# A change to a kernel

A Trainium2 kernel in raw Bass. Each change is traced through the code before it is run; then its result is given, and at the end why.

## The inputs

From the reference program:

~~~python
D_MODEL = 1024
BATCH = 1
SEQ = 1024
DEPTH = 2
GRID_W = 64
CTX_LEN = 256
N_EVEN = (DEPTH + 1) // 2
N_ODD = DEPTH // 2
D_FF = -(-(8 * D_MODEL) // (3 * 256)) * 256
NORM_EPS = 1e-6
D_HY = D_MODEL // 2
HY_ORDER = 2
HY_SHORT = 3
HY_EMB = 33
HY_BANDS = (HY_EMB - 1) // 2
HY_FILTER_ORDER = 64
HY_FAST_DECAY = 0.3
HY_SLOW_DECAY = 1.5
HY_TARGET = 1e-2
MLA_HEADS = 8
MLA_NOPE = 64
MLA_ROPE = 32
MLA_V = 64
MLA_Q_RANK = 384
MLA_KV_RANK = 256
MLA_SCALE = (MLA_NOPE + MLA_ROPE) ** -0.5
ROPE_AXIS = MLA_ROPE // 2
ROPE_BASE = 10000.0
Q_BLOCK = 128
EVEN_IN = (HY_ORDER + 1) * D_HY + MLA_Q_RANK + MLA_KV_RANK + MLA_ROPE
EVEN_MIX = D_HY + MLA_HEADS * MLA_V
D_RNN = 1280
RG_BLOCKS = 10
RG_BW = D_RNN // RG_BLOCKS
RG_CONV = 4
RG_C = 8.0
kernel_name = 'hybrid_hyena_mla_rglru_flow_block'
~~~

The reference program's inputs, by name, type and shape:

~~~text
x: float32 [1, 1024, 1024]
c: float32 [1, 1024]
ctx: float32 [1, 256, 1024]
c_ctx: float32 [1024]
ada_w: float32 [2, 1024, 6144]
ada_b: float32 [2, 6144]
norm1_g: float32 [2, 1024]
norm2_g: float32 [2, 1024]
ffn_w_in: float32 [2, 1024, 5632]
ffn_w_out: float32 [2, 2816, 1024]
ev_w_in: float32 [1, 1024, 2208]
hy_short_w: float32 [1, 3, 1536]
hy_short_b: float32 [1, 1536]
hy_w1: float32 [1, 33, 64]
hy_b1: float32 [1, 64]
hy_w2: float32 [1, 64, 64]
hy_b2: float32 [1, 64]
hy_w3: float32 [1, 64, 1024]
hy_freq: float32 [1, 64]
hy_bias: float32 [1, 2, 512]
mla_q_norm_g: float32 [1, 384]
mla_w_uq: float32 [1, 384, 768]
mla_kv_norm_g: float32 [1, 256]
mla_w_ukv: float32 [1, 256, 1024]
mla_qk_g_q: float32 [1, 96]
mla_qk_g_k: float32 [1, 96]
ev_w_out: float32 [1, 1024, 1024]
rg_w_in: float32 [1, 1024, 2560]
rg_conv_w: float32 [1, 4, 1280]
rg_conv_b: float32 [1, 1280]
rg_w_a: float32 [1, 2, 10, 128, 128]
rg_b_a: float32 [1, 2, 1280]
rg_w_x: float32 [1, 2, 10, 128, 128]
rg_b_x: float32 [1, 2, 1280]
rg_lambda: float32 [1, 2, 1280]
rg_w_out: float32 [1, 1280, 1024]
~~~

## The kernel

This version passes the check below. Parts that the changes do not touch are left out, as marked.

~~~python
import math
from contextlib import ExitStack, contextmanager
import numpy as np
import concourse.bass as bass
from concourse import mybir
F32 = mybir.dt.float32
F32R = mybir.dt.float32r
ACT = mybir.ActivationFunctionType
ALU = mybir.AluOpType
AX_X = mybir.AxisListType.X
P = 128
D = 1024
KT = D // P
LAT, CTX = 1024, 256
T = LAT + CTX
NT = T // P
EPS = 1e-6
# ... lines 18 to 21 left out
D_HY = 512
CT = D_HY // P
Q_RANK, KV_RANK, ROPE = 384, 256, 32
NOPE, VD, HEADS = 64, 64, 8
QD = NOPE + ROPE
LT = (Q_RANK + KV_RANK) // P
# ... lines 28 to 51 left out
SS0 = 2000
WS = KT * P
W0 = SS0 + T
S0 = W0 + 2 * WS
X0 = S0 + 4 * WS
H0 = X0 + KT * T
# ... lines 58 to 87 left out
        self.eng, self.sem, self.n, self.extra = eng, sem, 0, 0
# ... lines 89 to 97 left out
        before = self.n
# ... lines 99 to 111 left out
class Kernel:
    def __init__(self, nc, ctx, dram):
        self.nc, self.ctx, self.d, self.placed, self.past = nc, ctx, dram, {}, []
        self.bank = ctx.enter_context(nc.psum_tensor("bank", [P, 8, BANK], F32))
        self.acc = [self.bank[:, 3 * s:3 * s + 3, :].rearrange("p b n -> p (b n)") for s in range(2)]
        self.w = [self.at(f"w_raw{s}", W0 + s * WS, [P, WS]) for s in range(2)]
        self.w_hi = [self.at(f"w_hi{s}", S0 + 2 * s * WS, [P, WS], F32R) for s in range(2)]
        self.w_lo = [self.at(f"w_lo{s}", S0 + (2 * s + 1) * WS, [P, WS], F32R) for s in range(2)]
        self.x = self.at("x", X0, [P, KT, T])
        self.h_pair = self.at("h_pair", H0, [P, 2, KT, T], F32R)
        self.h_hi, self.h_lo = self.h_pair[:, 0], self.h_pair[:, 1]
        self.ss = self.at("ss", SS0, [P, T])
        self.c = c = {name: self.at("c_" + name, at, [P, n]) for name, (at, n) in CONSTS.items()}
        self.ident, self.ones, self.mods, self.coef = c["ident"], c["ones"], c["mods"], c["coef"]
# ... lines 126 to 135 left out
        self.acc_free = [self.sem(f"sums_read{s}") for s in range(2)]
        self.stat_full, self.ms_ready, self.sd_ready = self.sem("stat_full"), self.sem("ms_ready"), self.sem("sd_ready")
        self.rstd_ready, self.bc_full, self.rr_ready = self.sem("rstd_ready"), self.sem("bc_full"), self.sem("rr_ready")
        self.xr_ready, self.h_ready = self.sem("xr_ready"), self.sem("h_ready")
        self.x_stored = self.sem("x_stored")
        self.x_new, self.sq_ready, self.ss_done = self.sem("x_new"), self.sem("sq_ready"), self.sem("ss_done")
# ... lines 142 to 147 stand in the diff
        assert X0 + 9664 + NT * ROPE <= H0
        self.hy_z = self.at("h_z", R0, [P, CT, T])
        self.hy_gate = self.at("h_gate", H0, [P, CT, T])
        self.hy_spec = self.at("h_spec", H0 + 5120, [P, 14, D_HY])
        self.hy_tf = self.at("h_tf", H0 + 12288, [P, TAB])
        self.hy_landed, self.hy_spec_in, self.hy_gate_in = self.sem("y_landed"), self.sem("y_spec_in"), self.sem("y_gate_in")
        home = {"hi": (8, 9, 0, 1, 4, 5, 6, 7), "lo": (2, 3, 10, 11, 12, 13, 14, 15)}
        self.ev_hi, self.ev_lo = ([self.at(f"ev_{part}{kk}", H0 + n * T, [P, T], F32R) for kk, n in enumerate(home[part])]
                                  for part in ("hi", "lo"))
        self.ev_z_hi, self.ev_z_lo, self.ev_z_ctx = self.sem("ev_z_hi"), self.sem("ev_z_ready"), self.sem("ev_z_ctx")
        self.zt_full, self.zt_read = self.sem("y_ztf"), self.sem("y_ztr")
        CH = D_HY // 2
        self.hy_in, self.hy_gates = (self.hy_gate, self.hy_z), (self.hy_z, self.hy_gate)
        self.hy_zt = [[self.at(f"h_zt{o}{h}", at, [P, M_LAT, CH]) for h, at in enumerate(places)]
                      for o, places in enumerate(((R0, H0 + 17792), (X0 + 7168, H0 + 18304)))]
        self.hy_xh = [[self.at(f"h_xh{o}{h}", at, [P, 12, CH]) for h, at in enumerate(places)]
                      for o, places in enumerate(((SS0, H0 + 14720), (X0, X0 + 14 * CH)))]
        self.hy_bt = [[self.at(f"h_bt{o}{h}", at, [P, 10, CH]) for h, at in enumerate(places)]
                      for o, places in enumerate(((R0 + 2048, R0 + 2048), (S0, H0 + 14720)))]
# ... lines 167 to 172 stand in the diff
            self.placed[key] = self.nc.alloc_sbuf_tensor_at(name, shape, dt, offset=BASE + 4 * word)
        return self.placed[key]
    def sem(self, name):
        return self.ctx.enter_context(self.nc.semaphore(name))
    def stage_sem(self, name):
        made = self.nc.alloc_semaphore(name=name)
        self.past.append(made)
        return made
# ... lines 181 to 197 left out
def full(use):
    return use + 2
def split_hi(k, e, s, pair, sem, count):
    e.wait_ge(k.w_full[s], pair * 16 + 16)
    e.wait_ge(sem, count)
    e.activation(k.w_hi[s][:, :], k.w[s][:, :], ACT.Copy).then_inc(k.split_hi[s], 1)
# ... lines 204 to 207 left out
def product(k, e, s, out, kt, rhs, tokens, at=0, stride=P, first=True, last=True, ready=None, base=0):
    for kk in range(kt):
        if ready:
            e.wait_ge(ready, base + kk + 1)
        hi, lo = rhs(kk)
# ... lines 213 to 220 left out
def first_pair(k, e, pair, use, rhs, tokens, base):
# ... lines 222 to 224 left out
    for kk, s in FIRST_ORDER:
        if s == 0:
            e.wait_ge(k.hi_ready, base + kk + 1)
        hi, lo = rhs(kk)
# ... lines 229 to 244 left out
def spare(k, e, count, bank=0):
# ... lines 246 to 250 left out
class Norm:
    def __init__(self, k, n, ss=None, rr_at=R0 + T):
        self.ss = ss or k.ss
# ... lines 254 to 284 left out
    def invert(self, k, e):
        t = self.tiles
        e.wait_ge(k.stat_full, self.n + 1)
        e.tensor_scalar(k.stat[:, 0:t], k.bank[:, 6, 0:t], 1.0 / D, EPS, ALU.mult, ALU.add).then_inc(k.ms_ready, 1)
        e.wait_ge(k.sd_ready, self.n + 1)
        e.reciprocal(k.rstd[:, 0:t], k.stat[:, 0:t]).then_inc(k.rstd_ready, 1)
    def apply(self, k, e):
        def low(kk):
            e.wait_ge(k.hi_ready, self.h_base + kk + 1)
            for who, a, b in self.people:
                ins = e.scalar_tensor_tensor(
                    out=k.h_lo[:, kk, a:b], in0=self.xr[:, kk % 2, a:b], scalar=k.coef_b(self.n, who, kk),
                    in1=k.h_hi[:, kk, a:b].bitcast(F32), op0=ALU.add, op1=ALU.subtract)
            ins.then_inc(k.h_ready, 1)
        for kk in range(KT):
# ... lines 300 to 316 left out
    def invert_root(self, k, e):
        t, n = self.tiles, self.n
        e.wait_ge(k.ms_ready, n + 1)
        e.activation(k.stat[:, 0:t], k.stat[:, 0:t], ACT.Sqrt).then_inc(k.sd_ready, 1)
    def copy_spread(self, k, e):
        for c, (c0, m) in enumerate(self.chunks):
            e.wait_ge(k.bc_full, self.bcs + c + 1)
            e.activation(self.rr[:, c0:c0 + m], k.bank[:, 7 - c % 2, 0:m], ACT.Copy).then_inc(k.rr_ready, 1)
    def modulate(self, k, e):
        n = self.n
        for kk in range(KT):
# ... lines 328 to 331 left out
ADA_FIRST = 2 * KT
ADA_EARLY = 48 - ADA_FIRST
EARLY_BUFS = 4
EARLY_COLUMN_STEPS = 6
class Stream:
    def __init__(self, k):
# ... lines 338 to 340 left out
        self.sums, self.read, self.columns = (k.sem(f"ada_{n}") for n in ("sums", "read", "columns"))
# ... lines 342 to 352 left out
    def products(self, k, e, n):
# ... lines 354 to 356 left out
        if n >= 2:
            e.wait_ge(self.read, n - 1)
        for half in range(2):
# ... lines 360 to 363 left out
        mm.then_inc(self.sums, 1)
    def turn(self, k, e, n):
        e.wait_ge(self.read, n + 1)
        e.matmul(self.turned(k, n), self.row[n % 2][:, :], k.c["pick"][:, :], start=True, stop=True).then_inc(self.columns, 1)
    def copy(self, k, e, n):
        e.wait_ge(self.sums, n + 1)
        if n >= 2:
            e.wait_ge(self.columns, n - 1)
        e.activation(self.row[n % 2][:, :], self.sums_of(k, n), ACT.Copy).then_inc(self.read, 1)
    def scales(self, k, e, steps, n):
        mods = k.mods[:, :].rearrange("p (m w) -> p m w", w=2)
        gain = k.gains[:, n * KT:(n + 1) * KT]
        for who in range(2):
            shift = mods[:, 24 * n:24 * n + 8, who]
            scale = mods[:, 24 * n + 8:24 * n + 16, who]
# ... lines 379 to 381 left out
    def first_columns(self, k, e, steps):
        part = k.mods[:, :].rearrange("p (m w) -> p m w", w=2)[:, 0:ADA_FIRST, :]
        bias = k.ada_b[:, 0:ADA_FIRST].unsqueeze(2).to_broadcast([P, ADA_FIRST, 2])
        steps(e.tensor_tensor(part, part, bias, ALU.add))
        self.scales(k, e, steps, 0)
    def early_columns(self, k, e, steps):
# ... lines 388 to 390 left out
        bias = k.ada_b[:, ADA_FIRST:48].unsqueeze(2).to_broadcast([P, ADA_EARLY, 2])
# ... lines 392 to 394 left out
        steps = Steps(e, self.column_steps)
        steps.n = EARLY_COLUMN_STEPS
# ... lines 397 to 402 left out
        for n, who, at in ((2, 0, 0), (2, 1, 0), (3, 0, 24)):
# ... lines 404 to 407 left out
def butterfly_lat(e, steps, x, y, t):
    def add(o, a, b, lag=0):
# ... lines 410 to 413 left out
        steps(e.scalar_tensor_tensor(out=o, in0=a, scalar=c, in1=b, op0=ALU.mult, op1=op), lag)
    def scale(o, a, c, lag=0):
# ... lines 416 to 446 left out
    steps(e.scalar_tensor_tensor(out=y[:, 1], in0=x[:, 1], scalar=-0.5, in1=x[:, 0], op0=ALU.mult, op1=ALU.add))
# ... lines 448 to 471 left out
def prologue(k):
# ... lines 473 to 479 left out
    sq = k.at("sq_first", R0, [P, KT, T])
    ss = k.at("ss_first", R0 + KT * T, [P, T])
# ... lines 482 to 498 left out
    with nc.Block() as block:
        @block.sync
        def _(e):
# ... lines 502 to 509 left out
            e.dma_start(k.c["pick"][:, :], d["pick"]).then_inc(vectors_landed, 16)
            e.dma_start(k.ones[:, :], d["ones"]).then_inc(ones_landed, 16)
            e.dma_start(k.ident[:, :], d["ident"]).then_inc(ones_landed, 16)
# ... lines 513 to 520 left out
        def _(e):
            for s in range(2):
                e.sem_inc(k.acc_free[s], 1)
                e.sem_inc(k.acc_full[s], 1)
# ... lines 525 to 551 left out
        def _(e):
            setup = Steps(e, decay_steps)
            steps = Steps(e, steps_sem)
            def reduce_angle(n):
                sums = k.acc[0]
# ... lines 557 to 580 left out
            e.tensor_tensor(ss[:, :], sq[:, 0, :], sq[:, 4, :], ALU.add).then_inc(ss_ready, 1)
# ... lines 582 to 588 left out
        def _(e):
# ... lines 590 to 595 left out
            e.activation(sp[:, 20:40], sp[:, 0:20], ACT.Exp, scale=-1.0).then_inc(acts, 1)
            def square(kk):
                e.wait_ge(x_landed, 16)
                e.activation(sq[:, kk, :], k.x[:, kk, :], ACT.Square).then_inc(x_sq, 1)
# ... lines 600 to 620 left out
            e.activation(k.mods[:, 0:2 * ADA_FIRST], k.bank[:, 3, 0:2 * ADA_FIRST], ACT.Copy).then_inc(mods_read, 1)
        @block.gpsimd
        def _(e):
            e.memset(k.silu_c[:, :], 0.0).then_inc(padded, 1)
            for kk in range(1, KT // 2):
# ... lines 626 to 628 left out
                e.tensor_tensor(sq[:, 0, :], sq[:, 0, :], sq[:, kk, :], ALU.add).then_inc(part_done, 1)
            e.sem_inc(k.sq_ready, KT)
            e.sem_inc(k.ss_done, KT)
# ... lines 632 to 639 left out
        for kk in ((4, 5, 6, 7) if i == 2 else (1, 3, 5, 7)):
# ... lines 641 to 644 left out
        at = [(b, kk) for kk in range(4, KT)] + [(b + 1, kk) for kk in (3, 4)]
        for m in range(tiles):
            events[at[m]].append(("tile", p, m))
        at = [(b + 2, kk) for kk in range(2, KT)] + [(b + 3, kk) for kk in (1, 2, 3)]
# ... lines 649 to 652 left out
def even_in(k):
    nc, d, ph = k.nc, k.d, PH["ev_in"]
    norm, ada = k.norm0, k.ada
    lat = k.at("lat", R0, [P, LT, T])
    rope = k.at("rope", R0 + 6400, [P, T])
    uc = k.at("uc", R0 + 7680, [P, 2, T])
    CH = D_HY // 2
# ... lines 660 to 675 left out
    ITEMS, CONV = 2 * ph.pairs, 12
# ... lines 677 to 693 left out
    with nc.Block() as block:
# ... lines 695 to 708 left out
        def _(e):
            def filter_inputs(p):
                order, half = FILTER_PASSES[p]
                cols = slice(order * D_HY + half * CH, order * D_HY + (half + 1) * CH)
                e.dma_start(win[:, :, :], d["window"][:, :, half * CH:(half + 1) * CH]).then_inc(pass_landed, 16)
                for c in range(2):
                    e.dma_start(w3[64 * c:64 * c + HID_F, :], d["hy_w3"][:, cols]).then_inc(pass_landed, 16)
                e.dma_start(bias_row[0:1, :], d["hy_bias"][:, cols]).then_inc(pass_landed, 16)
            e.sem_inc(uc_free, 2)
# ... lines 718 to 720 left out
            for i in range(CONV):
# ... lines 722 to 724 left out
                e.sem_inc(uc_free, 1)
# ... lines 726 to 731 left out
        def _(e):
            def tile(i):
# ... lines 734 to 736 left out
                for kk in range(KT):
                    hi, lo = k.rhs_h(kk)
# ... lines 739 to 769 left out
            def spectrum(p, g):
# ... lines 771 to 777 left out
                x, spread = (xh, SPREAD_LAT[r]) if part == "lat" else (xh_ctx, SPREAD_CTX[r])
# ... lines 779 to 781 left out
            for i in range(2, ITEMS):
                tile(i)
        @block.scalar
        def _(e):
            def copy_spectrum(p, g):
                order, half = FILTER_PASSES[p]
                chans = slice(half * CH, (half + 1) * CH)
# ... lines 789 to 792 left out
                out = (spec if part == "lat" else spec_ctx)[:, 2 * pos:2 * pos + 2, :]
                e.activation(out, k.bank[:, 7, :].rearrange("p (n c) -> p n c", n=2), ACT.Copy).then_inc(spec_read, 1)
                if g == NP - 1:
                    e.wait_ge(spec_read, NP * (p + 1))
                    e.dma_start(d["spec_lat"][order][:, :, chans], spec[:, :, :]).then_inc(spec_stored, 16)
                    e.dma_start(d["spec_ctx"][order][:, :, chans], spec_ctx[:, :, :]).then_inc(spec_stored, 16)
            norm.modulate(k, e)
            for i in range(ITEMS):
# ... lines 801 to 806 stand in the diff
                    e.activation(uc[:, s, :], k.acc[s][:, 0:T], ACT.Identity, scale=taps[:, i, 1:2],
                                 bias=k.hy_b[:, i:i + 1]).then_inc(centre, 1)
                elif i < CONV + LT:
                    if i == CONV:
                        e.wait_ge(hw_ready, NM * len(FILTER_PASSES))
                    if i == CONV + 2:
                        e.wait_ge(xh_ready, 2 * len(FILTER_PASSES))
                        e.wait_ge(spec_stored, 32 * len(FILTER_PASSES))
                    e.activation(lat[:, i - CONV, :], k.acc[s][:, 0:T], ACT.Copy).then_inc(k.acc_free[s], 1)
                else:
                    e.activation(rope[0:ROPE, :], k.acc[s][0:ROPE, 0:T], ACT.Copy).then_inc(k.acc_free[s], 1)
                for kk in range(KT if 1 <= i < ITEMS - 1 else 0):
                    for kind, *which in EVENTS[i + 1, kk]:
                        if kind == "spread":
                            q, = which
                            e.wait_ge(c_spread, q + 1)
                            e.activation(c_row[:, q, :], k.bank[:, 6, :], ACT.Copy).then_inc(c_copied, 1)
# ... lines 824 to 826 left out
        def _(e):
            steps = Steps(e, steps_sem)
            def weigh(p, m):
                first, count = TILES[m]
                tiles = slice(first, first + count)
# ... lines 832 to 834 left out
            def butterflies(p):
# ... lines 836 to 844 left out
                e.sem_inc(xh_ready, 1)
                butterfly_lat(e, steps, hw[:, 0:M_LAT], xh, spec[:, 0:10])
                e.sem_inc(xh_ready, 1)
            def row_sums(n):
# ... lines 849 to 857 left out
                e.sem_inc(early_used, 1)
            norm.apply(k, e)
            for i in range(ITEMS):
# ... lines 861 to 863 left out
                if i < CONV:
                    e.wait_ge(centre, i + 1)
                    n = 0
                    for a, b in ((0, LAT), (LAT, T)):
                        for tap, lo, hi, sh in ((0, a + 1, b, -1), (2, a, b - 1, 1)):
                            ins = e.scalar_tensor_tensor(
                                out=uc[:, s, lo:hi], in0=k.acc[s][:, lo + sh:hi + sh],
                                scalar=taps[:, i, tap:tap + 1], in1=uc[:, s, lo:hi], op0=ALU.mult, op1=ALU.add)
# ... lines 872 to 877 left out
                    e.sem_inc(done, 1)
                for kk in range(KT if 1 <= i < ITEMS - 1 else 0):
                    for kind, *which in EVENTS[i + 1, kk]:
                        if kind == "rows":
                            row_sums(*which)
                        if kind == "tile":
                            p, m = which
                            weigh(p, m)
                            if m == NM - 1:
                                butterflies(p)
# ... lines 888 to 893 stand in the diff
        e.dma_start(t[:, :, :], d[name]).then_inc(k.m_landed, 16)
    e.dma_start(k.gq[:, :], d["gq"]).then_inc(k.m_landed, 16)
    e.dma_start(k.gk[:, :], d["gk"]).then_inc(k.m_landed, 16)
    e.dma_start(k.cos[:, :, :], d["cos"]).then_inc(k.m_landed, 16)
def fold_gains(k, e):
    e.wait_ge(k.m_landed, 80)
    for kk in range(3):
# ... lines 901 to 906 stand in the diff
    rope = k.at("rope", R0 + 6400, [P, T])
# ... lines 908 to 938 stand in the diff
    two = lambda a: a.rearrange("p (b h) c -> p b h c", b=2)
    turned = lambda s, half: k.bank[0:QD, 4 * s + 2 * half:4 * s + 2 * half + 2, :].rearrange("p b (h c) -> p b h c", c=P)
    tokens = lambda a, t: a[0:QD, :, t * P:(t + 1) * P].rearrange("p (b h) c -> p b h c", b=2)
    with nc.Block() as block:
        @block.sync
        def _(e):
            e.dma_start(sin[:, :, :], d["sin"]).then_inc(sin_landed, 16)
            e.dma_start(gain[0:QD, :], d["head_gain"]).then_inc(sin_landed, 16)
# ... lines 947 to 952 stand in the diff
                e.tensor_tensor(sqc[:, s, 0:4:3, :], sqc[:, s, 0:4:3, :], sqc[:, s, 1:5:3, :], ALU.add).then_inc(sq_added, 1)
                e.wait_ge(sq_added, 2 * t + 1)
                e.tensor_tensor(sqc[:, s, 0, :], sqc[:, s, 0, :], sqc[:, s, 2, :], ALU.add).then_inc(sq_added, 1)
        @block.tensor
        def _(e):
            def products(t):
# ... lines 959 to 975 stand in the diff
                mm.then_inc(sums, 1)
# ... lines 977 to 983 stand in the diff
                for h in range(HEADS):
# ... lines 985 to 991 stand in the diff
                turn(t - 1)
            turn(NT - 1)
        @block.scalar
        def _(e):
            def square(t):
                if t >= 2:
                    e.wait_ge(sums, t - 1)
                e.activation(sqc[:, t % 2, :, :], lat[:, :, t * P:(t + 1) * P], ACT.Square).then_inc(sq_ready, 1)
            def queries_out(t):
                e.wait_ge(trq_full, t + 1)
                e.activation(tokens(qT, t), turned(t % 2, 0), ACT.Copy, scale=gain[0:QD, 0:1]).then_inc(q_out, 1)
# ... lines 1003 to 1034 stand in the diff
            for a in range(2):
                for g in range(2):
                    c = 16 * g + 8 * a
# ... lines 1038 to 1084 stand in the diff
    qT = k.at("qT", H0 + 10240, [P, HEADS, T])
    v = k.at("v", X0, [P, NT, HEADS * VD])
    k_hi, k_lo, q_hi, q_lo = ([k.at(f"a_{name}{n}", at + m * T, [P, T], F32R) for n, at in enumerate((R0, X0 + 5120))]
                              for m, name in enumerate(("khi", "klo", "qhi", "qlo")))
    acc = k.at("a_psum", R0 + 5120, [P, 2, 2, BANK])
    ctx_raw = k.at("a_ctx_raw", R0 + 7168, [P, CTX])
    ctx_ri = k.at("a_ctx_ri", R0 + 7424, [P, CTX])
    mx = k.at("a_mx", R0 + 7680, [P, 2, 16], F32R)
    ident_r = k.at("a_ident", R0 + 7712, [P, P], F32R)
    assert R0 + 7840 <= ATT0
    DEPTH = 7
    pT = k.at("probsT", S0, [P, DEPTH, BANK])
    rs = k.at("a_rs", S0 + DEPTH * BANK, [P, BANK])
    attT = k.at("attT", ATT0, [P, 4, T])
    hi_ready, lo_ready, edges = k.stage_sem("a_hi"), k.stage_sem("a_lo"), k.stage_sem("a_edges")
    s_full, mx_done, slot_full, slot_read = k.stage_sem("a_scores"), k.stage_sem("a_max"), k.stage_sem("a_slot"), k.stage_sem("a_slot_read")
    pv_done, ri_ready, att_done, sum_done = (k.stage_sem("a_" + n) for n in ("pv", "ri", "att", "psum"))
    exp_loaded, first_hi = k.stage_sem("a_exp"), k.stage_sem("a_first_hi")
    ci_ready, ctx_done, turn_steps = k.stage_sem("a_ci"), k.stage_sem("a_ctx"), k.stage_sem("a_turn_steps")
# ... lines 1104 to 1116 left out
    def slots(own_row, unit, sums, row, context, turn=None):
# ... lines 1118 to 1142 left out
    with nc.Block() as block:
# ... lines 1144 to 1153 left out
        def _(e):
            def high(h):
                if h >= 2:
                    e.wait_ge(slot_full, unit_slot[(h - 1) * UNITS - 1] + 1)
                e.tensor_copy(k_hi[h % 2][0:QD, :], kT[0:QD, h, :]).then_inc(hi_ready, 1)
                e.tensor_copy(q_hi[h % 2][0:QD, :], qT[0:QD, h, :]).then_inc(hi_ready, 1)
            e.tensor_copy(q_hi[0][0:QD, :], qT[0:QD, 0, :]).then_inc(hi_ready, 2)
            e.tensor_copy(ident_r[:, :], k.ident[:, :]).then_inc(edges, 1)
# ... lines 1162 to 1177 left out
        def _(e):
            def scores(h, j):
# ... lines 1180 to 1182 left out
                if h or j >= 8:
                    e.wait_ge(mx_done, h * NT + j)
# ... lines 1185 to 1195 left out
            def spread(h, p):
                e.wait_ge(mx_done, h * NT + 2 * p + 2 if h or p == 4 else 8)
# ... lines 1198 to 1275 left out
        def _(e):
            def maximum(h, j):
                e.wait_ge(s_full, h * NT + j + 1)
                e.reduce_max(mx[:, h % 2, j:j + 1], score_sums(h, j)[:, 0:T if j < 8 else CTX], AX_X).then_inc(mx_done, 1)
# ... lines 1280 to 1287 left out
            def invert(h, c):
                e.wait_ge(slot_read, sum_slot[h] + 1)
                part = rs[:, c * CTX:(c + 1) * CTX]
                e.reciprocal(part, part).then_inc(ri_ready, 1)
            def scale(h, c):
                e.wait_ge(ri_ready, 2 * h + 2)
                e.wait_ge(pv_done, (h + 1) * NT)
# ... lines 1295 to 1297 left out
            def invert_ctx(h):
                e.wait_ge(slot_read, ctx_slot[h] + 1)
                e.reciprocal(ctx_ri[0:64, :], ctx_raw[64:128, :]).then_inc(ci_ready, 1)
# ... lines 1301 to 1320 left out
            e.tensor_copy(k_hi[0][0:QD, :], kT[0:QD, 0, :]).then_inc(first_hi, 1)
# ... lines 1322 to 1371 left out
        def _(e):
            def row(h, p):
                slot = row_slot[h, p]
                e.wait_ge(slot_full, slot + 1)
                e.activation(q_hi[h % 2][96:97, 256 * p:256 * (p + 1)], k.bank[96:97, slot_bank(slot), 0:256], ACT.Copy,
                             scale=-1.0).then_inc(slot_read, 1)
            def exps(u):
# ... lines 1379 to 1381 left out
                if old >= 0 and old % UNITS < 20:
                    e.wait_ge(pv_done, old // UNITS * NT + old % UNITS // 2 + 1)
# ... lines 1384 to 1388 left out
            def context(h):
# ... lines 1390 to 1393 left out
                e.activation(ctx_raw[:, :], k.bank[:, slot_bank(slot), 0:CTX], ACT.Copy).then_inc(slot_read, 1)
            def row_sums(h):
# ... lines 1396 to 1399 left out
                e.activation(rs[:, :], k.bank[:, slot_bank(slot), :], ACT.Copy).then_inc(slot_read, 1)
            row96 = lambda a: a[96:97, :].rearrange("p (b n) -> p b n", n=P)
            ones = k.ones[96:97, :].unsqueeze(1).to_broadcast([1, NT, P])
            for n in range(2):
                e.activation(row96(k_hi[n]), ones, ACT.Copy).then_inc(edges, 1)
                e.activation(row96(k_lo[n]), ones, ACT.Copy, scale=0.0).then_inc(edges, 1)
                e.activation(row96(q_lo[n]), ones, ACT.Copy, scale=0.0).then_inc(edges, 1)
# ... lines 1407 to 1410 left out
def out_pass(k, e, s, kk, w, x, first=False, last=False, chunks=CHUNKS[T]):
    for c, m in chunks:
        mm = e.matmul(k.acc[s][:, c:c + m], w[s][:, kk * P:(kk + 1) * P], x[kk][:, c:c + m], start=first, stop=last)
    return mm
def out_ahead(k, e, yr_read, sums):
    ph = PH["ev_out"]
    for s in range(2):
        e.wait_ge(k.split_hi[s], ph.w0 + 1)
        e.wait_ge(k.acc_free[s], ph.a0 + 1)
        e.wait_ge(yr_read, 2 * sums)
        for n, kk in enumerate(EV_ORDER[0:6]):
# ... lines 1422 to 1425 left out
        for n, kk in enumerate(EV_ORDER[0:6]):
# ... lines 1427 to 1429 left out
        for kk in EV_ORDER[4:6]:
            for w in (k.w_hi, k.w_lo):
                out_pass(k, e, s, kk, w, k.ev_hi, chunks=[(LAT, CTX)])
def turn_pair(k, e, order, h, m, bank):
    CH = D_HY // 2
# ... lines 1435 to 1469 left out
def hyena(k):
    nc, d = k.nc, k.d
    CH = D_HY // 2
# ... lines 1473 to 1506 left out
    sums = lambda h: k.bank[:, 4 * h:4 * h + 3, :].rearrange("p b n -> p (b n)")
    with nc.Block() as block:
# ... lines 1509 to 1630 left out
        def _(e):
# ... lines 1632 to 1636 left out
            def product_terms(order, part, h, pos):
# ... lines 1638 to 1641 left out
                hr, hi = (table[:, 2 * pos + n, h * CH:(h + 1) * CH] for n in range(2))
# ... lines 1643 to 1713 left out
            for order in range(2):
# ... lines 1715 to 1719 left out
                for pos in range(NL):
                    read = product_terms(order, "lat", 0, pos)
# ... lines 1722 to 1726 left out
                for pos in range(NL):
                    read = product_terms(order, "lat", 1, pos)
                e.wait_ge(sp_read, read)
                e.wait_ge(spec_in, 32 + 32 * order)
                for pos in range(2):
                    for h in range(2):
                        read = product_terms(order, "ctx", h, pos)
# ... lines 1734 to 1782 left out
def even_out(k):
# ... lines 1784 to 1789 left out
    sq = k.at("sq_ev", R0 + CT * T, [P, 2, T])
    source = lambda kk: z[:, kk, :] if kk < CT else attT[:, kk - CT, :]
    rows = gate_rows(k, 0, 2)
    with nc.Block() as block:
# ... lines 1794 to 1804 left out
        def _(e):
            def high(s, kk):
                e.wait_ge(k.ev_z_hi, EV_ORDER.index(kk) + 1)
                out_pass(k, e, s, kk, k.w_hi, k.ev_hi)
                out_pass(k, e, s, kk, k.w_lo, k.ev_hi)
            def low(s, kk):
                n = EV_ORDER.index(kk)
                e.wait_ge(k.ev_z_lo, n + 1)
                mm = out_pass(k, e, s, kk, k.w_hi, k.ev_lo, last=(n == KT - 1))
                if n == KT - 1:
                    mm.then_inc(k.acc_full[s], 1)
# ... lines 1816 to 1877 left out
        self.half = h = self.tokens // 2
        self.banks, self.cols = (1, h) if h <= BANK else (2, h // 2)
# ... lines 1880 to 1891 left out
        at = R0 + room + 3 * WS
# ... lines 1893 to 1915 left out
def ffn_by_seven(k, layer):
# ... lines 1917 to 1932 left out
    sq = k.at("sq_ffn", R0, [P, 2, T])
    rows = gate_rows(k, layer, 5)
    half = KT // 2
    sem = lambda name: (k.sem if last else k.stage_sem)(f"f{layer}_{name}")
# ... lines 1937 to 1962 left out
    with nc.Block() as block:
# ... lines 1964 to 2033 left out
        def _(e):
            norm.tensor(k, e)
            def three(pieces, c1, s, hi, lo, r, ready=None):
                for n, (w, x) in enumerate(((k.w_hi[s], hi), (k.w_lo[s], hi), (k.w_hi[s], lo))):
                    if ready and n == 2:
                        e.wait_ge(*ready)
                    for half_pieces, h in pieces:
                        for out, c in half_pieces:
                            mm = e.matmul(out, w[:, c1:c1 + P], x[h][:, c:c + f.cols], start=(r == 0 and n == 0),
                                          stop=(r == KT - 1 and n == 2))
                return mm
# ... lines 2045 to 2132 left out
        def _(e):
# ... lines 2134 to 2150 left out
            def t_hi(j, kk):
                e.wait_ge(t_sum, {T3: KH, T2: KH, T1: 3 * KH, T4: 3 * KH}[j] + kk + 1)
                if j == T3:
                    for p, a, b in segments(1):
                        ins = e.activation(f.q_hi[j][:, kk, a - H:b - H], f.q_raw[j][:, kk, a - H:b - H], ACT.Identity,
                                           bias=col(step_bias, p, kk))
# ... lines 2157 to 2255 left out
        def _(e):
# ... lines 2257 to 2271 left out
            def scale(r):
# ... lines 2273 to 2498 left out
def rg_lru(k):
# ... lines 2500 to 2518 left out
    bias = k.rg_ba[:, :].rearrange("p (n g) -> p n g", g=4)
# ... lines 2520 to 2522 left out
    w1, a1, base, half = ph_out.w0, ph_out.a0, k.sqs, RT // 2
# ... lines 2524 to 2528 left out
    sq = k.at("sq_rg", R0 + KT * LAT, [P, 2, LAT])
# ... lines 2530 to 2535 left out
    with nc.Block() as block:
# ... lines 2537 to 2577 left out
        def _(e):
# ... lines 2579 to 2604 left out
            def high(t, b):
                e.wait_ge(y_hi_done, b + 1)
                one(t, b, 0, y_hi, first=(b == 0))
                one(t, b, 1, y_hi)
            def low(t, b):
                e.wait_ge(y_lo_done, b + 1)
                return one(t, b, 0, y_lo, last=(b == RT - 1))
# ... lines 2612 to 2638 left out
        def _(e):
# ... lines 2640 to 2644 left out
            def branches(i):
                e.wait_ge(k.acc_full[0], full(i * 3 + a0))
                e.activation(xc[:, :], k.acc[0][:, 0:T], ACT.Identity, scale=taps[:, i, 2:3],
                             bias=k.rg_b[:, bass.ds(i, 1)]).then_inc(centre, 1)
# ... lines 2649 to 2700 left out
        def _(e):
# ... lines 2702 to 2704 left out
            def convolution(i):
                e.wait_ge(centre, i + 1)
                n = 0
                for tap, sh in ((0, -2), (1, -1), (3, 1)):
                    for lo0, hi0 in ((0, LAT), (LAT, T)):
                        lo, hi = lo0 + max(0, -sh), hi0 - max(0, sh)
# ... lines 2711 to 2796 left out
def _tables():
    t0, q = np.arange(P)[:, None], np.arange(P)[None, :]
    fwd, inv = [], []
    for r in ORDER_LAT:
        ang = 2.0 * np.pi * (t0 * q / P + r * t0 / N_LAT)
        c, s = np.cos(ang), np.sin(ang)
        two = 1.0 if r in (0, 6) else 2.0
# ... lines 2804 to 2813 left out
        kk = np.arange(length, dtype=np.float32)
# ... lines 2815 to 2818 left out
        half = length // 2
# ... lines 2820 to 2824 left out
def _rope_tables():
# ... lines 2826 to 2828 left out
    cos, sin = np.ones((T, ROPE), np.float32), np.zeros((T, ROPE), np.float32)
# ... lines 2830 to 2837 left out
    kk, mm = w.shape
# ... lines 2839 to 2846 left out
def layout(inp):
# ... lines 2848 to 2892 left out
    o["pick"] = np.ascontiguousarray(np.tile(np.eye(32, 2, dtype=np.float32), (4, 1)))
# ... lines 2894 to 2915 left out
~~~

## The check

Each version is built for the chip and then run in the instruction-level simulator with its race detector on. The run must end, and the outputs must be finite and agree with the reference within bounds. A version can fail by a data race, a semaphore race, a deadlock, NaN or inf, wrong values, a read of memory that it has not written, or a refusal by the build. The simulator fills memory that was never written with NaN and refuses most reads of bytes that still belong to an earlier tile.

## Change 1, to the kernel above

~~~diff
--- before.py
+++ after.py
@@ -142,6 +142,11 @@
         self.sqs = 0
         self.wq = self.at("wq", X0 + 5120, [P, 3, HEADS * QD])
         self.wkv = self.at("wkv", X0 + 7424, [P, 2, HEADS * (NOPE + VD)])
+        self.wq_lo = self.at("wq_lo", X0 + 5120, [P, 3, HEADS * QD], F32R)
+        self.wkv_lo = self.at("wkv_lo", X0 + 7424, [P, 2, HEADS * (NOPE + VD)], F32R)
+        self.wq_hi = self.at("wq_hi", SS0, [P, 3, HEADS * QD], F32R)
+        self.wkv_hi = self.at("wkv_hi", SS0 + 2304, [P, 2, HEADS * (NOPE + VD)], F32R)
+        assert SS0 + 2304 + 2048 <= S0 + WS
         self.gq = self.at("gq", X0 + 9472, [P, QD])
         self.gk = self.at("gk", X0 + 9568, [P, QD])
         self.cos = self.at("cos", X0 + 9664, [P, NT, ROPE])
@@ -167,6 +172,7 @@
         assert SS0 + 12 * CH <= S0 and 2048 + 10 * CH <= CT * T and 14720 + 12 * CH <= 17792
         self.hy_v_in, self.xh_ready, self.sp_full = self.sem("y_v_in"), self.sem("y_xh"), self.sem("y_spf")
         self.m_landed, self.m_folded = self.sem("m_landed"), self.sem("m_folded")
+        self.m_hi, self.m_lo = self.sem("m_hi"), self.sem("m_lo")
     def at(self, name, word, shape, dt=F32):
         key = (word, tuple(shape), str(dt))
         if key not in self.placed:
@@ -801,6 +807,8 @@
                 s, pair = i % 2, i // 2
                 if pair + 1 < ph.pairs:
                     split_hi(k, e, s, w0 + pair + 1, k.acc_full[s], full(a0 + pair))
+                if i == ITEMS - 1:
+                    projections_hi(k, e)
                 e.wait_ge(k.acc_full[s], full(a0 + pair))
                 if i < CONV:
                     e.wait_ge(uc_free, i + 1)
@@ -888,6 +896,7 @@
                 if i + 2 == ITEMS:
                     ada.early_columns(k, e, Steps(e, ada.column_steps))
             fold_gains(k, e)
+            projections_lo(k, e)
 def latent_inputs(k, e):
     d = k.d
     for t, name in ((k.wq, "w_uq"), (k.wkv, "w_ukv")):
@@ -901,6 +910,20 @@
         e.tensor_scalar(k.wq[:, kk, :], k.wq[:, kk, :], k.g_lat[:, kk:kk + 1], None, ALU.mult).then_inc(k.m_folded, 1)
     for kk in range(2):
         e.tensor_scalar(k.wkv[:, kk, :], k.wkv[:, kk, :], k.g_lat[:, 3 + kk:4 + kk], None, ALU.mult).then_inc(k.m_folded, 1)
+def projections_hi(k, e):
+    for kk in range(3):
+        e.wait_ge(k.m_folded, kk + 1)
+        e.activation(k.wq_hi[:, kk, :], k.wq[:, kk, :], ACT.Copy).then_inc(k.m_hi, 1)
+    for kk in range(2):
+        e.wait_ge(k.m_folded, kk + 4)
+        e.activation(k.wkv_hi[:, kk, :], k.wkv[:, kk, :], ACT.Copy).then_inc(k.m_hi, 1)
+def projections_lo(k, e):
+    for kk in range(3):
+        e.wait_ge(k.m_hi, kk + 1)
+        e.tensor_tensor(k.wq_lo[:, kk, :], k.wq[:, kk, :], k.wq_hi[:, kk, :].bitcast(F32), ALU.subtract).then_inc(k.m_lo, 1)
+    for kk in range(2):
+        e.wait_ge(k.m_hi, kk + 4)
+        e.tensor_tensor(k.wkv_lo[:, kk, :], k.wkv[:, kk, :], k.wkv_hi[:, kk, :].bitcast(F32), ALU.subtract).then_inc(k.m_lo, 1)
 def latents(k):
     nc, d = k.nc, k.d
     lat = k.at("lat", R0, [P, LT, T])
@@ -908,31 +931,38 @@
     kT = k.at("kT", H0, [P, HEADS, T])
     qT = k.at("qT", H0 + 10240, [P, HEADS, T])
     v = k.at("v", X0, [P, NT, HEADS * VD])
-    wq, wkv, gq, gk, cos = k.wq, k.wkv, k.gq, k.gk, k.cos
+    gq, gk, cos = k.gq, k.gk, k.cos
+    lat_hi, lat_lo = k.at("lat_hi", H0, [P, HEADS, T], F32R), k.at("lat_lo", H0 + 10240, [P, HEADS, T], F32R)
+    hi_done, lo_done = k.stage_sem("m_lat_hi"), k.stage_sem("m_lat_lo")
     sin = k.at("sin", R0 + 7680, [P, NT, ROPE])
-    sqc = k.at("sqc", S0, [P, 2, LT, P])
+    sqc = k.at("sqc", S0 + WS, [P, 2, LT, P])
     at = R0 + 8000
     assert at + 4488 <= END
     qb = k.at("qb", at, [P, 2, HEADS, QD])
     kb = k.at("kb", at + 1536, [P, 2, HEADS, QD])
     sqq = k.at("sqq", at + 3072, [P, HEADS, QD])
     sqk = k.at("sqk", at + 3840, [P, HEADS, NOPE])
-    sqr = k.at("sqr", at + 4352, [P, ROPE])
-    krow = k.at("krow", at + 4384, [P, 1, ROPE])
-    kout = k.at("kout", at + 4416, [P, 1, ROPE])
+    krow = k.at("krow", S0 + WS + 1280, [P, NT, ROPE])
+    kout = k.at("kout", S0 + WS + 2176, [P, NT, ROPE])
+    kr_tmp = k.at("kr_tmp", S0 + WS + 2176 + NT * ROPE, [P, NT, ROPE])
+    kr_st = k.at("kr_st", at + 4352, [P, 16])
+    assert WS + 2176 + 2 * NT * ROPE <= 4 * WS
+    kr_full, kr_sq, kr_ms, kr_sd, kr_read, eps_set = (k.stage_sem("m_kr_" + n) for n in ("full", "sq", "ms", "sd", "read", "eps"))
     st = k.at("st", at + 4448, [P, 8])
     ss = k.at("hs", at + 4456, [P, 32])
-    t1 = k.at("rot1", S0 + 1280, [P, HEADS, ROPE])
-    t2 = k.at("rot2", S0 + 1536, [P, HEADS, ROPE])
+    t1 = k.at("rot1", S0 + WS + 1280, [P, HEADS, ROPE])
+    t2 = k.at("rot2", S0 + WS + 1536, [P, HEADS, ROPE])
     sin_landed, sq_ready, sq_added = k.stage_sem("m_sin"), k.stage_sem("m_sq"), k.stage_sem("m_sq_added")
     cos_q = k.at("cos_q", at + 4488, [P, NT, ROPE])
-    sin_q = k.at("sin_q", S0 + 1792, [P, NT, ROPE])
-    gain = k.at("head_gain", S0 + 2112, [P, 2])
+    sin_q = k.at("sin_q", S0 + WS + 1792, [P, NT, ROPE])
+    gain = k.at("head_gain", S0 + WS + 2112, [P, 2])
     assert at + 4488 + NT * ROPE <= END
     sums, trq_full, trk_full = k.stage_sem("m_sums"), k.stage_sem("m_trq"), k.stage_sem("m_trk")
     ms, sd, banks_read, hss, hsd, tok = (k.stage_sem("m_" + n) for n in ("ms", "sd", "banks_read", "hss", "hsd", "tok"))
     q_out, k_out = k.stage_sem("m_q_out"), k.stage_sem("m_k_out")
     steps_sem = k.stage_sem("m_steps")
+    eps = st[:, 6:7]
+    kr = k.bank[:, 7, 0:NT * ROPE].rearrange("p (t c) -> p t c", c=ROPE)
     HH = HEADS // 2
     qps = lambda s: k.bank[:, 4 * s:4 * s + 2, 0:HH * QD].rearrange("p b (h c) -> p b h c", c=QD)
     kvps = lambda s: k.bank[:, 4 * s + 2:4 * s + 4, :].rearrange("p b (h c) -> p b h c", c=NOPE + VD)
@@ -947,6 +977,7 @@
             e.wait_ge(sin_landed, 32)
         @block.gpsimd
         def _(e):
+            e.memset(eps, EPS).then_inc(eps_set, 1)
             for t in range(NT):
                 s = t % 2
                 e.wait_ge(sq_ready, t + 1)
@@ -959,17 +990,22 @@
                 s, cols = t % 2, slice(t * P, (t + 1) * P)
                 if t >= 2:
                     e.wait_ge(q_out, t - 1)
+                e.wait_ge(lo_done, t + 1)
+                three = lambda kk, hi, lo: ((lat_hi[:, kk, cols], hi), (lat_hi[:, kk, cols], lo), (lat_lo[:, kk, cols], hi))
                 for half in range(2):
                     for kk in range(3):
-                        e.matmul(k.bank[:, 4 * s + half, 0:HH * QD], lat[:, kk, cols],
-                                 wq[:, kk, half * HH * QD:(half + 1) * HH * QD], start=(kk == 0), stop=(kk == 2))
+                        for n, (x, w) in enumerate(three(kk, k.wq_hi, k.wq_lo)):
+                            e.matmul(k.bank[:, 4 * s + half, 0:HH * QD], x, w[:, kk, half * HH * QD:(half + 1) * HH * QD],
+                                     start=(kk == 0 and n == 0), stop=(kk == 2 and n == 2))
                 if t >= 2:
                     e.wait_ge(k_out, t - 1)
+                if t == 1:
+                    e.wait_ge(kr_read, 1)
                 for half in range(2):
                     for kk in range(2):
-                        e.matmul(k.bank[:, 4 * s + 2 + half, :], lat[:, 3 + kk, cols],
-                                 wkv[:, kk, half * 512:(half + 1) * 512], start=(kk == 0), stop=(kk == 1))
-                e.transpose(k.bank[:, 4 * s + 1, 384:384 + ROPE], rope[0:ROPE, cols], k.ident[0:ROPE, 0:ROPE])
+                        for n, (x, w) in enumerate(three(3 + kk, k.wkv_hi, k.wkv_lo)):
+                            e.matmul(k.bank[:, 4 * s + 2 + half, :], x, w[:, kk, half * 512:(half + 1) * 512],
+                                     start=(kk == 0 and n == 0), stop=(kk == 1 and n == 2))
                 e.wait_ge(sq_added, 2 * t + 2)
                 for kk, c in ((0, 384), (3, 386)):
                     mm = e.matmul(k.bank[:, 4 * s, c:c + 1], sqc[:, s, kk, :], k.ones[:, 0:1], start=True, stop=True)
@@ -977,7 +1013,7 @@
             def turn(t):
                 s = t % 2
                 e.wait_ge(tok, t + 1)
-                e.wait_ge(banks_read, t * 4 + 4)
+                e.wait_ge(banks_read, t * 3 + 3)
                 for h in range(HEADS):
                     mm = e.transpose(k.bank[0:QD, 4 * s + h // 4, (h % 4) * P:(h % 4 + 1) * P], qb[:, s, h, :], k.ident[:, :])
                 mm.then_inc(trq_full, 1)
@@ -985,7 +1021,10 @@
                     mm = e.transpose(k.bank[0:QD, 4 * s + 2 + h // 4, (h % 4) * P:(h % 4 + 1) * P], kb[:, s, h, :],
                                      k.ident[:, :])
                 mm.then_inc(trk_full, 1)
-            e.wait_ge(k.m_folded, 5)
+            for t in range(NT):
+                mm = e.transpose(kr[:, t, :], rope[0:ROPE, t * P:(t + 1) * P], k.ident[0:ROPE, 0:ROPE])
+            mm.then_inc(kr_full, 1)
+            e.wait_ge(k.m_lo, 5)
             products(0)
             for t in range(1, NT):
                 products(t)
@@ -1003,32 +1042,53 @@
             def keys_out(t):
                 e.wait_ge(trk_full, t + 1)
                 e.activation(tokens(kT, t), turned(t % 2, 1), ACT.Copy, scale=gain[0:QD, 1:2]).then_inc(k_out, 1)
+            def high(t):
+                cols = slice(t * P, (t + 1) * P)
+                e.activation(lat_hi[:, 0:LT, cols], lat[:, :, cols], ACT.Copy).then_inc(hi_done, 1)
+            high(0)
             square(0)
+            high(1)
             square(1)
+            e.wait_ge(kr_full, 1)
+            e.activation(kr_tmp[:, :, :], kr, ACT.Square).then_inc(kr_sq, 1)
+            high(2)
+            e.wait_ge(eps_set, 1)
+            e.wait_ge(kr_ms, 1)
+            e.activation(kr_st[:, 0:NT], kr_st[:, 0:NT], ACT.Sqrt, scale=1.0 / ROPE, bias=eps).then_inc(kr_sd, 1)
             e.wait_ge(sin_landed, 32)
             for t in range(NT):
                 s = t % 2
-                e.wait_ge(ms, t + 1)
-                e.activation(st[:, 2:4], st[:, 0:2], ACT.Sqrt).then_inc(sd, 1)
+                e.wait_ge(sums, t + 1)
+                e.activation(st[:, 2:3], k.bank[:, 4 * s, 384:385], ACT.Sqrt, scale=1.0 / Q_RANK, bias=eps).then_inc(ms, 1)
+                e.activation(st[:, 3:4], k.bank[:, 4 * s, 386:387], ACT.Sqrt, scale=1.0 / KV_RANK, bias=eps).then_inc(sd, 1)
+                e.wait_ge(hss, t * 2 + 1)
+                e.activation(two(sqq[:, :, :]), qps(s), ACT.Square, scale=st[:, 4:5]).then_inc(banks_read, 1)
                 if t:
                     queries_out(t - 1)
-                e.wait_ge(hss, t * 2 + 1)
-                e.activation(two(sqq[:, :, :]), qps(s), ACT.Square, scale=st[:, 4:5]).then_inc(banks_read, 1)
                 e.activation(two(sqk[:, :, :]), kvps(s)[:, :, :, 0:NOPE], ACT.Square, scale=st[:, 5:6]).then_inc(banks_read, 1)
-                e.activation(sqr[:, :], k.bank[:, 4 * s + 1, 384:384 + ROPE], ACT.Square).then_inc(banks_read, 1)
                 if t:
                     keys_out(t - 1)
                 e.activation(v[:, t, :].rearrange("p (b h c) -> p b h c", b=2, c=VD), kvps(s)[:, :, :, NOPE:],
                              ACT.Copy, scale=st[:, 5:6]).then_inc(banks_read, 1)
                 e.wait_ge(hss, t * 2 + 2)
-                e.activation(ss[:, 0:25], ss[:, 0:25], ACT.Sqrt).then_inc(hsd, 1)
+                e.activation(ss[:, 0:16], ss[:, 0:16], ACT.Sqrt, scale=1.0 / NOPE, bias=eps).then_inc(hsd, 1)
+                e.activation(ss[:, 16:24], ss[:, 16:24], ACT.Sqrt, scale=1.0 / ROPE, bias=eps).then_inc(hsd, 1)
                 if t + 2 < NT:
                     square(t + 2)
+                if t + 3 < NT:
+                    high(t + 3)
             queries_out(NT - 1)
             keys_out(NT - 1)
         @block.vector
         def _(e):
             steps = Steps(e, steps_sem)
+            def low(t):
+                cols = slice(t * P, (t + 1) * P)
+                e.wait_ge(hi_done, t + 1)
+                e.tensor_tensor(lat_lo[:, 0:LT, cols], lat[:, :, cols], lat_hi[:, 0:LT, cols].bitcast(F32), ALU.subtract
+                                ).then_inc(lo_done, 1)
+            low(0)
+            low(1)
             e.wait_ge(sin_landed, 32)
             gain_r = gq[:, NOPE:QD].unsqueeze(1).to_broadcast([P, NT, ROPE])
             steps(e.tensor_tensor(cos_q[:, :, :], cos[:, :, :], gain_r, ALU.mult))
@@ -1038,47 +1098,51 @@
                     other = gq[:, NOPE + 16 * g + 8 * (1 - a):NOPE + 16 * g + 8 * (1 - a) + 8]
                     steps(e.tensor_tensor(sin_q[:, :, c:c + 8], sin[:, :, c:c + 8],
                                           other.unsqueeze(1).to_broadcast([P, NT, 8]), ALU.mult))
+            e.wait_ge(kr_sq, 1)
+            e.tensor_reduce(kr_st[:, 0:NT], kr_tmp[:, :, :], AX_X, ALU.add).then_inc(kr_ms, 1)
+            e.wait_ge(kr_sd, 1)
+            steps(e.reciprocal(kr_st[:, 0:NT], kr_st[:, 0:NT]))
+            steps(e.tensor_tensor(krow[:, :, :], kr, kr_st[:, 0:NT].unsqueeze(2).to_broadcast([P, NT, ROPE]), ALU.mult))
+            e.sem_inc(kr_read, 1)
+            steps(e.tensor_tensor(krow[:, :, :], krow[:, :, :], gk[:, NOPE:QD].unsqueeze(1).to_broadcast([P, NT, ROPE]), ALU.mult))
+            steps(e.tensor_tensor(kout[:, :, :], krow[:, :, :], cos[:, :, :], ALU.mult))
+            for a in range(2):
+                for g in range(2):
+                    c, other = 16 * g + 8 * a, 16 * g + 8 * (1 - a)
+                    steps(e.tensor_tensor(kr_tmp[:, :, c:c + 8], krow[:, :, other:other + 8], sin[:, :, c:c + 8], ALU.mult))
+            steps(e.tensor_tensor(kout[:, :, :], kout[:, :, :], kr_tmp[:, :, :], ALU.add))
             for t in range(NT):
                 s = t % 2
-                q, kk_, kr = qb[:, s, :, :], kb[:, s, :, :], k.bank[:, 4 * s + 1, 384:384 + ROPE]
-                e.wait_ge(sums, t + 1)
-                steps(e.tensor_scalar(st[:, 0:1], k.bank[:, 4 * s, 384:385], 1.0 / Q_RANK, EPS, ALU.mult, ALU.add))
-                e.tensor_scalar(st[:, 1:2], k.bank[:, 4 * s, 386:387], 1.0 / KV_RANK, EPS, ALU.mult, ALU.add).then_inc(ms, 1)
+                q, kk_ = qb[:, s, :, :], kb[:, s, :, :]
+                e.wait_ge(ms, t + 1)
                 e.wait_ge(sd, t + 1)
                 e.reciprocal(st[:, 4:6], st[:, 2:4]).then_inc(hss, 1)
+                if t + 2 < NT:
+                    low(t + 2)
                 e.wait_ge(hss, t * 2 + 1)
-                e.wait_ge(banks_read, t * 4 + 1)
+                e.wait_ge(banks_read, t * 3 + 1)
                 steps(e.tensor_reduce(ss[:, 0:8], sqq[:, :, 0:NOPE], AX_X, ALU.add), 1)
-                steps(e.tensor_reduce(ss[:, 16:24], sqq[:, :, NOPE:QD], AX_X, ALU.add), 2)
-                e.wait_ge(banks_read, t * 4 + 2)
-                steps(e.tensor_reduce(ss[:, 8:16], sqk[:, :, :], AX_X, ALU.add), 3)
-                e.wait_ge(banks_read, t * 4 + 3)
-                steps(e.tensor_reduce(ss[:, 24:25], sqr[:, :], AX_X, ALU.add), 1)
-                steps(e.tensor_scalar(ss[:, 0:16], ss[:, 0:16], 1.0 / NOPE, EPS, ALU.mult, ALU.add), 1)
-                e.tensor_scalar(ss[:, 16:25], ss[:, 16:25], 1.0 / ROPE, EPS, ALU.mult, ALU.add).then_inc(hss, 1)
-                e.wait_ge(hsd, t + 1)
-                steps(e.reciprocal(ss[:, 0:25], ss[:, 0:25]))
+                steps(e.tensor_reduce(ss[:, 16:24], sqq[:, :, NOPE:QD], AX_X, ALU.add), 1)
+                steps(e.tensor_copy(kk_[:, :, NOPE:QD], kout[:, t:t + 1, :].to_broadcast([P, HEADS, ROPE])))
+                e.wait_ge(banks_read, t * 3 + 2)
+                e.tensor_reduce(ss[:, 8:16], sqk[:, :, :], AX_X, ALU.add).then_inc(hss, 1)
+                e.wait_ge(hsd, 2 * t + 2)
+                steps(e.reciprocal(ss[:, 0:24], ss[:, 0:24]))
                 steps(e.tensor_scalar(ss[:, 0:8], ss[:, 0:8], st[:, 4:5], None, ALU.mult), 1)
                 steps(e.tensor_scalar(ss[:, 16:24], ss[:, 16:24], st[:, 4:5], None, ALU.mult), 2)
                 steps(e.tensor_scalar(ss[:, 8:16], ss[:, 8:16], st[:, 5:6], None, ALU.mult), 2)
                 bc = lambda a, n: a.rearrange("p (b h) -> p b h", b=2).unsqueeze(3).to_broadcast([P, 2, HH, n])
-                steps(e.tensor_tensor(two(q[:, :, 0:NOPE]), qps(s)[:, :, :, 0:NOPE], bc(ss[:, 0:8], NOPE), ALU.mult), 2)
-                steps(e.tensor_tensor(two(q[:, :, NOPE:QD]), qps(s)[:, :, :, NOPE:QD], bc(ss[:, 16:24], ROPE), ALU.mult), 2)
-                steps(e.tensor_tensor(two(kk_[:, :, 0:NOPE]), kvps(s)[:, :, :, 0:NOPE], bc(ss[:, 8:16], NOPE), ALU.mult), 3)
-                steps(e.scalar_tensor_tensor(out=krow[:, 0, :], in0=kr, scalar=ss[:, 24:25], in1=gk[:, NOPE:QD],
-                                             op0=ALU.mult, op1=ALU.mult), 2)
-                for x, out, tmp1, tmp2, n, cs, sn in (
-                        (q[:, :, NOPE:QD], q[:, :, NOPE:QD], t1[:, :, :], t2[:, :, :], HEADS, cos_q, sin_q),
-                        (krow[:, :, :], kout[:, :, :], t1[:, 0:1, :], t2[:, 0:1, :], 1, cos, sin)):
-                    co = cs[:, t, :].unsqueeze(1).to_broadcast([P, n, ROPE])
-                    steps(e.tensor_tensor(tmp1, x, co, ALU.mult), 1)
-                    for a in range(2):
-                        pick = lambda y, b: y.rearrange("p h (g c) -> p h g c", g=2)[:, :, :, 8 * b:8 * b + 8]
-                        si = sn[:, t, :].rearrange("p (g c) -> p g c", g=2)[:, :, 8 * a:8 * a + 8]
-                        steps(e.tensor_tensor(pick(tmp2, a), pick(x, 1 - a),
-                                              si.unsqueeze(1).to_broadcast([P, n, 2, 8]), ALU.mult), 2 - 2 * a)
-                    steps(e.tensor_tensor(out, tmp1, tmp2, ALU.add))
-                e.tensor_copy(kk_[:, :, NOPE:QD], kout[:, :, :].to_broadcast([P, HEADS, ROPE])).then_inc(tok, 1)
+                steps(e.tensor_tensor(two(q[:, :, NOPE:QD]), qps(s)[:, :, :, NOPE:QD], bc(ss[:, 16:24], ROPE), ALU.mult), 1)
+                steps(e.tensor_tensor(two(q[:, :, 0:NOPE]), qps(s)[:, :, :, 0:NOPE], bc(ss[:, 0:8], NOPE), ALU.mult), 1)
+                x, cs, sn = q[:, :, NOPE:QD], cos_q, sin_q
+                steps(e.tensor_tensor(t1[:, :, :], x, cs[:, t, :].unsqueeze(1).to_broadcast([P, HEADS, ROPE]), ALU.mult), 1)
+                for a in range(2):
+                    pick = lambda y, b: y.rearrange("p h (g c) -> p h g c", g=2)[:, :, :, 8 * b:8 * b + 8]
+                    si = sn[:, t, :].rearrange("p (g c) -> p g c", g=2)[:, :, 8 * a:8 * a + 8]
+                    steps(e.tensor_tensor(pick(t2[:, :, :], a), pick(x, 1 - a),
+                                          si.unsqueeze(1).to_broadcast([P, HEADS, 2, 8]), ALU.mult), 1)
+                steps(e.tensor_tensor(two(kk_[:, :, 0:NOPE]), kvps(s)[:, :, :, 0:NOPE], bc(ss[:, 8:16], NOPE), ALU.mult), 1)
+                e.tensor_tensor(x, t1[:, :, :], t2[:, :, :], ALU.add).then_inc(tok, 1)
 def attention(k):
     nc, d = k.nc, k.d
     kT = k.at("kT", H0, [P, HEADS, T])
~~~

### Trace

1. Hunks, in order.
- Class: adds `wq_lo`/`wkv_lo` as F32R over `wq`/`wkv`, and `wq_hi`/`wkv_hi` from `SS0`, with semaphores `m_hi`, `m_lo`.
- `even_in`: the scalar queue calls `projections_hi` at item 17, and the vector queue calls `projections_lo` after `fold_gains`.
- `latents` layout: `lat_hi`/`lat_lo` go over `kT`/`qT`. `sqc`, `rot1`, `rot2`, `sin_q` and `head_gain` move by WS. `krow`/`kout` become `[P, NT, ROPE]`. `kr_tmp`, `kr_st`, `eps` and the `kr_*` semaphores are new.
- gpsimd: memset of `eps`.
- Tensor: three F32R products per tile, rope transposes into bank 7, and `banks_read` at 3 per tile.
- Scalar: Sqrt takes scale and bias, `high(t)` is added, and `ms`/`sd`/`hsd` are recounted.
- Vector: `low(t)`, key rope done once for all tiles, and the tile body reordered with new lags.

2. Space. SS0 = 2000, W0 = 3280, S0 = 5328, X0 = 9424. `wq_hi` has 3*768 = 2304 words, 2000..4304. `wkv_hi` has 2048, 4304..6352, and S0+WS = 6352, so the assert holds with equality. `sqc` is 6352..7632, `krow` 7632..7952, `t1` 7632..7888, `t2` 7888..8144, `sin_q` 8144..8464, gain 8464..8466, `kout` 8528..8848, `kr_tmp` 8848..9168. The limit assert reads 1024+2176+640 = 3840 <= 4096. `krow` shares bytes with `t1`/`t2`, but its last readers are the four `kr_tmp` steps, each with lag 0, ahead of the tile loop.

3. Does `projections_hi` overwrite live weights? There are 12+5+1 = 18 items and 9 pairs. At i = 17 the scalar queue has already waited for item 16's `acc_full`, so the readers of `w_hi[0]` (5328..6352) are done. Item 17 reads `w_hi[1]`/`w_lo[1]`, from 7376. Its raw slot, 4304..5328, is read by the vector split. That split precedes `fold_gains` on the vector queue, and the write waits `m_folded` 4. The split's own lines are left out. `ss` and whatever hidden buffers sit at SS0 cannot be settled from the print.

4. Can those waits deadlock? The scalar queue at i = 17 needs `m_folded`, from the vector queue after its loop. At i = 17 the vector event loop is empty (`1 <= i < ITEMS - 1`) and `i < CONV` is false, so nothing visible waits on scalar item 17. Then `projections_lo` waits `m_hi`, which scalar raises without further need. The `wq_lo` write over `wq` follows the completed high read, in place element by element. No cycle appears.

5. Bank 7. Ten transposes fill 320 columns, and the last raises `kr_full`. Scalar squares them, vector reduces the SBUF copy after `kr_sq`, and the later vector read of bank 7 follows `kr_sd`. `products(0)` uses banks 0 to 3. `products(1)` writes banks 6 and 7 only after `e.wait_ge(kr_read, 1)`, issued after a lag-0 step. That closes the collision.

6. High and low latents. `high(0..2)` come before the loop and `high(t+3)` in iteration t. `low(0)`, `low(1)` come first and `low(t+2)` in iteration t. For t = 0, `low(2)` waits `hi_done` 3: available. For t = 7, `low(9)` needs 10, supplied by `high(9)` in scalar iteration 6. `products(t)` waits `lo_done` t+1. `queries_out(t)`/`keys_out(t)` overwrite column block t after `turn(t)`, which follows `products(t)` on the tensor queue, whose matmuls complete in program order. Both splits write F32R.

7. Counts per tile. `hss` gets the reciprocal and the reduction of `ss[8:16]`: 2t+1 and 2t+2. `hsd` gets two: wait 2t+2. `banks_read` gets sqq, sqk and v: 3t+3. For t = 0, 5 and 9 these give `hss` 2, 12, 20 and `banks_read` 3, 18, 30. All waits match. `eps` is written by the memset and guarded by `eps_set`. A `[P,1]` bias in SBUF is legal for these Sqrt activations.

8. What does the lag of `steps` mean? The body of `Steps.__call__` is left out, but the old sequence pins it down. `steps(ins, lag)` takes an instruction already issued, so its wait can only come after it, for n - lag. Call the old scalings A = `ss[0:8]` lag 1, B = `ss[16:24]` lag 2, C = `ss[8:16]` lag 2. After C, n-2 covers A, and the next instruction reads `ss[0:8]`. That product's lag 2 then covers B, and the next reads `ss[16:24]`. Its lag 2 covers C, and the next reads `ss[8:16]`. The old waits fit their readers exactly.

9. The new order. A, B, C keep lags 1, 2, 2 as unchanged context. The next instruction is now
`steps(e.tensor_tensor(two(q[:, :, NOPE:QD]), qps(s)[:, :, :, NOPE:QD], bc(ss[:, 16:24], ROPE), ALU.mult), 1)`.
It reads B's output. With n = 3 after C, counting from A, the wait demands 1, so A only. B is the second-last instruction and nothing waits for it. Does another semaphore cover it? `hsd` 2t+2 and the lag-0 reciprocal both precede A. None stands between B and the rope product.

10. Does queue order close it? The Trainium skill's Vector page warns that the pipeline drain does not make a same-engine read-after-write safe. It also reports that one intervening vector op removed the staleness measured there. C intervenes, so values on silicon may be right. That is an observation on timing, not an ordering edge, and the kernel otherwise gives every such pair in this tile body a semaphore wait. The write of `ss[16:24]` and its read stay unordered in every tile.

11. Rest of the tile. The rope product's lag 1 covers C, and the nope product reads A's output. Its lag 1 covers the rope product before `t1` reads x. The t1 step's lag 1 covers the nope product. The two `t2` steps with lag 1 cover `t1` and the first half. The key product's lag 1 covers the second half, so the last add has both inputs. `tok` rides on that add, with the key product ahead of it on the strict-FIFO vector queue. The reductions: `ss[0:8]` and `ss[16:24]`, then the lag-0 copy, so both are complete before `ss[8:16]` raises `hss`. Only step 9's pair is short by one.

12. Weighing. Space, operands, counts and the new cross-engine waits close where printed. The fault is the B to rope-product dependency, present from tile 0, after the swap left C's lag at 2. The race detector is expected to report it before any value is compared. The remaining doubt is the hidden body of `Steps` and how strictly same-engine pairs are judged. Forecast: a data race on `ss[:, 16:24]`.

Verdict before the run: it fails with a data race (chance of passing: 21 in 100).

### Result

The version failed with a data race.

~~~text
RaceCondition: Single-core race (core 0)
READ(hs_3801) without proper synchronization with prior op WRITE(hs_3801) which is DVE instruction #455, but this READ is only synchronized with DVE instructions through #454.
Prior Instruction I-4641 : DVE TensorScalarPtr wait:S[m_steps]>=18 out=[dt.float32@hs_3801_set+16:[[32, 128], [1, 8]]] in=[dt.float32@hs_3801_set+16:[[32, 128], [1, 8]], dt.float32@st_3800_set+4:[[8, 128], [1, 1]]] op0=AluOpType.mult reverse0=False op1=AluOpType.bypass reverse1=False apply_transpose=False is_tensor_scalar_addr=False is_scalar_tensor_tensor=False is_tensor_tensor_scan=False negate_second_output=False  update:S[m_steps]++1
Current Instruction I-4645 : DVE TensorTensor wait:S[m_steps]>=19 out=[dt.float32@qb_3792_set+64:[[1536, 128], [96, 8], [1, 32]]] in=[dt.float32@bank_set+64:[[4096, 128], [512, 2], [96, 4], [1, 32]], dt.float32@hs_3801_set+16:[[32, 128], [1, 8], [0, 32]]] op=AluOpType.mult  update:S[m_steps]++1
~~~

## Trying a fix

Step 9 found it: B is instruction #455, the write of `ss[:, 16:24]` (`hs_3801` from column 16), and the rope product is I-4645. The lag 2 after C yields its `m_steps` wait of 19; B raises the count to 20.

~~~diff
--- before.py
+++ after.py
@@ -1131,5 +1131,5 @@
                 steps(e.tensor_scalar(ss[:, 0:8], ss[:, 0:8], st[:, 4:5], None, ALU.mult), 1)
                 steps(e.tensor_scalar(ss[:, 16:24], ss[:, 16:24], st[:, 4:5], None, ALU.mult), 2)
-                steps(e.tensor_scalar(ss[:, 8:16], ss[:, 8:16], st[:, 5:6], None, ALU.mult), 2)
+                steps(e.tensor_scalar(ss[:, 8:16], ss[:, 8:16], st[:, 5:6], None, ALU.mult), 1)
                 bc = lambda a, n: a.rearrange("p (b h) -> p b h", b=2).unsqueeze(3).to_broadcast([P, 2, HH, n])
                 steps(e.tensor_tensor(two(q[:, :, NOPE:QD]), qps(s)[:, :, :, NOPE:QD], bc(ss[:, 16:24], ROPE), ALU.mult), 1)
~~~

With lag 1 the wait after C becomes 20 in tile 0 and covers both A and B, in every later tile alike. The number of increments is unchanged, so no later count moves, and the wait is for instructions already issued, so it cannot deadlock. The remaining lags of the tile fit their readers. A fault hidden so far may still show, most likely where left-out lines use the words from `SS0`, or in later tiles. Chance of passing: 77 in 100.

The patched version passed the check.

The pass confirms the cure: the scaling of `ss[:, 16:24]` is now ordered before the rope product in every tile. Nothing of the change is lost. No other printed reader in the tile is short of a wait. The forecast's doubt about the words from `SS0` rested on left-out lines; the check found no fault there. The patched version was not run on a chip.

## Why change 1 failed

The rule: `steps` waits for its count less the lag, so, unless another wait or an explicit drain orders the pair, the waits set ahead of a line must reach each producer that the line reads. Before the change the nope product followed C and needed only A; its own lag 2 then covered B for the rope product.

Chip harm is unclear: the Trainium skill's Vector page denies that the DRAIN orders such a pair, yet in its measurements one intervening vector op removed the staleness, and here C stands between the two.

The trace in hindsight. The forecast was right. Steps 8 and 9 decided it, and they hold: the lag rule derived from the old order, and the finding that "the wait demands 1, so A only". Step 8 rested on the left-out body of `Steps`; the waits in the message and the pass with lag 1 agree with its reading. Step 3 left the vector split and any hidden buffers at `SS0` open; the patched version keeps those lines, which settles them for the simulator only. The result also settles step 12's doubt about how strictly pairs on one engine are judged.

To carry over. When instructions under count-minus-lag waits are reordered, recompute for each reader the highest number that the waits ahead of it reach and compare it with its producer's number; a lower number is a fault only where no other wait or explicit drain orders the pair. Include waits set by unchanged lines just before the swap.
